# A change to a kernel

A Trainium2 kernel in raw Bass. Each change is traced through the code before it is run; then its result is given, and at the end why.

## The inputs

From the reference program:

~~~python
D_MODEL = 1024
BATCH = 1
SEQ = 512
DEPTH = 1
HEAD_DIM = 64
A_Q_HEADS = 6
A_KV_HEADS = 2
A_GROUPS = A_Q_HEADS // A_KV_HEADS
B_Q_HEADS = 6
B_KV_HEADS = 2
B_GROUPS = B_Q_HEADS // B_KV_HEADS
M_HEADS = 4
N_MEM = 256
GRID_W = 64
Q_BLOCK = 128
WINDOW = 128
ROPE_THETA = 10000.0
N_BRANCHES = 3
N_EXPERTS = 32
TOP_K = 4
D_EXPERT = D_MODEL
SWIGLU_ALPHA = 1.702
SWIGLU_LIMIT = 7.0
MOE_BLOCK = 128
EPS = 1e-6
A_Q = A_Q_HEADS * HEAD_DIM
A_KV = A_KV_HEADS * HEAD_DIM
B_Q = B_Q_HEADS * HEAD_DIM
B_KV = B_KV_HEADS * HEAD_DIM
M_Q = M_HEADS * HEAD_DIM
GATE_W = N_BRANCHES * D_MODEL
IN_WIDTH = A_Q + 2 * A_KV + B_Q + 2 * B_KV + M_Q + GATE_W
kernel_name = "hybrid_gated_gqa_window_memory_moe_encoder"
_drawn_inputs = setup_inputs
def setup_inputs(seed: int = 0) -> dict:
    key = jax.random.key(seed)
    ks = jax.random.split(key, 24)
    f32 = jnp.float32
    w = lambda k, shape, fan_in: jax.random.normal(k, shape, f32) * fan_in ** -0.5
    gain = lambda k, shape: 1.0 + 0.02 * jax.random.normal(k, shape, f32)
    small = lambda k, shape, sc: sc * jax.random.normal(k, shape, f32)
    L = DEPTH
    return {
        "x": jax.random.normal(ks[0], (BATCH, SEQ, D_MODEL), f32),
        "mem": jax.random.normal(ks[1], (BATCH, N_MEM, D_MODEL), f32),
        "norm_mix": gain(ks[2], (L, D_MODEL)),
        "w_in": w(ks[3], (L, D_MODEL, IN_WIDTH), D_MODEL),
        "q_norm_a": gain(ks[4], (L, HEAD_DIM)),
        "k_norm_a": gain(ks[5], (L, HEAD_DIM)),
        "sink_b": small(ks[6], (L, B_Q_HEADS), 0.5),
        "norm_mem": gain(ks[7], (L, D_MODEL)),
        "w_mem_kv": w(ks[8], (L, D_MODEL, 2 * M_Q), D_MODEL),
        "w_branch_a": w(ks[9], (L, A_Q, D_MODEL), A_Q),
        "w_branch_b": w(ks[10], (L, B_Q, D_MODEL), B_Q),
        "w_branch_m": w(ks[11], (L, M_Q, D_MODEL), M_Q),
        "w_out": w(ks[12], (L, D_MODEL, D_MODEL), D_MODEL),
        "norm_ffn": gain(ks[13], (L, D_MODEL)),
        "w_router": w(ks[14], (L, D_MODEL, N_EXPERTS), D_MODEL),
        "b_router": small(ks[15], (L, N_EXPERTS), 0.01),
        "w_gate_up": w(ks[16], (L, N_EXPERTS, D_MODEL, 2 * D_EXPERT), D_MODEL),
        "b_gate_up": small(ks[17], (L, N_EXPERTS, 2 * D_EXPERT), 0.02),
        "w_down": w(ks[18], (L, N_EXPERTS, D_EXPERT, D_MODEL), D_EXPERT),
        "b_down": small(ks[19], (L, N_EXPERTS, D_MODEL), 0.02),
        "norm_final": gain(ks[20], (D_MODEL,)),
    }
def setup_inputs(seed=0):
    import zlib
    import numpy as np
    out = dict(_drawn_inputs(seed))
    spreads = {}
    factors = {'norm_mix': 3.018,
     'q_norm_a': 6.422,
     'k_norm_a': 7.023,
     'sink_b': 61.576,
     'norm_mem': 5.471,
     'b_gate_up': 18.361,
     'b_down': 21.312,
     'norm_final': 8.678,
     'norm_ffn': 4.428,
     'b_router': 6.634}
    for name, (base, spread) in spreads.items():
        noise = np.random.default_rng([zlib.crc32(name.encode()), seed]).standard_normal(out[name].shape)
        drawn = base * np.exp(spread * noise) if base else spread * noise
        out[name] = __import__('jax').numpy.asarray(drawn.astype(out[name].dtype))
    for name, factor in factors.items():
        out[name] = (out[name] * factor).astype(out[name].dtype)
    return out
~~~

## The kernel

This version passes the check below. Parts that the changes do not touch are left out, as marked.

~~~python
from contextlib import ExitStack
import numpy as np
import concourse.bass as bass
from concourse import mybir
ALU = mybir.AluOpType
ACT = mybir.ActivationFunctionType
AX_X = mybir.AxisListType.X
F32 = mybir.dt.float32
F32R = mybir.dt.float32r
BF16 = mybir.dt.bfloat16
I32 = mybir.dt.int32
U32 = mybir.dt.uint32
P = 128
D = 1024
SEQ = 512
TB = SEQ // P
KD = D // P
N_MEM = 256
# ... lines 19 to 25 left out
SCALE = HD ** -0.5
MASKED = -1e30
N_EXP = 32
TOP_K = 4
ALPHA = 1.702
LIMIT = 7.0
SLOTS = 96
# ... lines 33 to 36 left out
CHOICES = TB * TOP_K
# ... lines 38 to 41 left out
COLS = 512
UNIT = KD * COLS
W_ROPE = 4 * TB * HD
def constants():
# ... lines 46 to 63 left out
    before = (p[:, None] < p[None, :]).astype(np.float32)
    counter = np.broadcast_to(p[None, :].astype(np.float32), (P, P))
# ... lines 66 to 69 left out
class Tally:
    def __init__(self, eng, sem, start=0):
        self.eng, self.sem, self.n = eng, sem, start
# ... lines 73 to 75 left out
    def link(self, ins):
        self.inc(ins)
        self.eng.wait_ge(self.sem, self.n)
def encoder_kernel(nc, x, mem, norm_mix, w_in, q_norm_a, k_norm_a, sink_b, norm_mem, w_mem_kv,
# ... lines 80 to 82 left out
    with ctx:
        KIB = 1024
        base = -(-nc.sbuf_base // 32) * 32
        ctx.enter_context(nc.sbuf_tensor("whole_sbuf", [P, (nc.sbuf_usable_end - base - 64) // 4], F32))
        def sb(name, shape, dt, at):
            return nc.alloc_sbuf_tensor_at(name, shape, dt, offset=base + at)
        def sem(name):
            return ctx.enter_context(nc.semaphore(name))
# ... lines 91 to 126 left out
        def small(name, shape, dt):
            nonlocal at
            t = sb(name, shape, dt, at)
            size = int(np.prod(shape[1:])) * (2 if dt == BF16 else 4)
            at += -(-size // 32) * 32
            return t
# ... lines 133 to 144 left out
        head_max = small("head_max", [P, 2, TB], F32)
        neg_max = small("neg_max", [P, 2, TB], F32)
        row_sum = small("row_sum", [P, 2, TB], F32)
# ... lines 148 to 154 stand in the diff
        cols = sb("cols", [P, 8], F32, 206 * KIB + 1024)
        ident_b = sb("ident_b", [P, P], BF16, 206 * KIB + 1056)
        ones = sb("ones", [P, P], F32, 206 * KIB + 1312)
        at = 112 * KIB
        x2_t = small("x2_t", [P, KD, P], F32)
        router_w = small("router_w", [P, KD, N_EXP], F32)
        router_g = small("router_g", [P, KD, N_EXP], F32)
        router_b = small("router_b", [P, N_EXP], F32)
        before = small("before", [P, P], F32)
        logits = small("logits", [P, TB, N_EXP], F32)
# ... lines 165 to 168 left out
        top_e = small("top_e", [P, TB, TOP_K], F32)
        top_sum = small("top_sum", [P, TB], F32)
        top_inv = small("top_inv", [P, TB], F32)
        one_hot = small("one_hot", [P, TB, N_EXP, TOP_K], F32)
        place_hot = sb("place_hot", [P, TB, N_EXP, TOP_K], F32, 112 * KIB)
        chosen = small("chosen", [P, TB, N_EXP], F32)
        chosen_sum = small("chosen_sum", [P, TB + 1, N_EXP], F32)
        count_gt = small("count_gt", [P, MOST_BLOCKS, N_EXP], F32)
        blocks = small("blocks", [P, N_EXP], F32)
        blocks_end = small("blocks_end", [P, 3, N_EXP], F32)
        blocks_start = small("blocks_start", [P, 3, N_EXP], F32)
# ... lines 180 to 182 left out
        place = small("place", [P, TB, N_EXP], F32)
# ... lines 184 to 187 left out
        dest_vals = small("dest_vals", [P, CHOICES, 2], F32)
        rank_0 = small("rank_0", [P, TB], F32)
        slot_hot_0 = small("slot_hot_0", [P, TB, SLOTS], F32)
        assert at <= 128 * KIB
# ... lines 192 to 197 stand in the diff
        h_w = [sb(f"h_w{i}", [P, 2 * D], F32R, at * KIB) for i, at in enumerate((0, 8, 16, 24, 128, 136, 112, 120))]
        xt_hi = sb("xt_hi", [P, KD, SLOTS], F32R, 160 * KIB)
        xt_lo = sb("xt_lo", [P, KD, SLOTS], F32R, 163 * KIB)
        xg = [sb(f"xg{i}", [SLOTS, D], F32, (166 + 4 * i) * KIB) for i in range(2)]
        at_hi = sb("at_hi", [P, KD, SLOTS], F32R, 174 * KIB)
        at_lo = sb("at_lo", [P, KD, SLOTS], F32R, 177 * KIB)
        sg_sb = sb("sg_sb", [SLOTS, D], F32, 180 * KIB)
        act_sb = sb("act_sb", [SLOTS, D], F32, 184 * KIB)
        y_sb = sb("y_sb", [SLOTS, D], F32, 188 * KIB)
# ... lines 207 to 209 left out
        mark_act = small("mark_act", [1, 1], F32)
        mark_pool = small("mark_pool", [1, 1], F32)
        y_gate = small("y_gate", [SLOTS, 2], F32)
# ... lines 213 to 215 left out
        slot_gates = small("slot_gates", [SLOTS, NJ], F32)
        no_rows = small("no_rows", [SLOTS, 1], I32)
        gather_row = small("gather_row", [SLOTS, 2], I32)
# ... lines 219 to 225 stand in the diff
        xf = sb("xf", [P, TB, D], F32, 96 * KIB)
# ... lines 227 to 232 stand in the diff
        x_in = [sem(f"x_in{t}") for t in range(TB)]
        mem_in = sem("mem_in")
        const_in = sem("const_in")
# ... lines 236 to 316 left out
        slots_ready = sem("slots_ready")
        xg_in = [sem(f"xg_in{i}") for i in range(2)]
        x_ps = sem("x_ps")
# ... lines 320 to 326 stand in the diff
        gs_ready = sem("gs_ready")
        act_ready = sem("act_ready")
        at_ps = sem("at_ps")
# ... lines 330 to 332 left out
        gate_kept = sem("gate_kept")
        added = sem("added")
        marked = sem("marked")
        rows_kept = sem("rows_kept")
        xf_in = [sem(f"xf_in{t}") for t in range(TB)]
        fgain_in = sem("fgain_in")
        fsq_done = sem("fsq_done")
# ... lines 340 to 366 left out
        BANK = [0 if u == 3 else 4 * (u % 2) for u in range(18)]
# ... lines 368 to 399 left out
        WIDTH = {"m": N_MEM, "a": SEQ, "b": 3 * P}
        PAIRS = (GROUPS, M_HEADS // 2, GROUPS)
# ... lines 402 to 427 left out
        def _(sp):
# ... lines 429 to 443 left out
            for h in range(8):
                gain = q_norm_a if h < N_Q else k_norm_a
                sp.dma_start(head_gain[:, h, :], gain.to_broadcast([P, HD])).then_inc(rope_in, 16)
            sp.dma_start(sinks[:], sink_b.to_broadcast([P, N_Q])).then_inc(rope_in, 16)
# ... lines 448 to 453 left out
            sp.dma_start(ffn_gain[:], norm_ffn.to_broadcast([P, D])).then_inc(router_in, 16)
            sp.wait_ge(gemm_ps, GEMMS[16])
            sp.dma_start(router_w[:], w_router[0].rearrange("(k p) e -> p k e", p=P)).then_inc(router_in, 16)
            sp.dma_start(router_b[:], b_router.to_broadcast([P, N_EXP])).then_inc(router_in, 16)
# ... lines 458 to 473 left out
            sp.dma_start(h2_rows[SEQ:SEQ + SLOTS, :], x[0, 0:SLOTS, :]).then_inc(rows_out, 16)
# ... lines 475 to 486 left out
            with sp.Fori(0, pairs_but_one) as i:
                for b in range(2):
                    e_gu = sp.value_load(job_table[0:1, 0, bass.ds(i * 2 + b + 1, 1)], min_val=0, max_val=N_EXP - 1)
                    e_dn = sp.value_load(job_table[0:1, 0, bass.ds(i * 2 + b, 1)], min_val=0, max_val=N_EXP - 1)
# ... lines 491 to 496 left out
            e_last = [sp.value_load(job_table[0:1, 0, bass.ds(pairs_but_one * 2 + b, 1)], min_val=0, max_val=N_EXP - 1) for b in range(2)]
            for p in range(PARTS + DN_PARTS):
# ... lines 499 to 501 left out
                    load_gu(e_last[1], m, p)
                else:
# ... lines 504 to 510 stand in the diff
                sp.wait_ge(out_ready, t + 1)
                sp.dma_start(out[0, t * P:(t + 1) * P, :], xf[:, t, :]).then_inc(out_done, 16)
            sp.wait_ge(out_done, 16 * TB)
        @block.scalar
        def _(act):
# ... lines 516 to 518 left out
            act.dma_start(counter[:], fixed[:, P:2 * P]).then_inc(const_in, 16)
            act.dma_start(cols[:], fixed[:, 2 * P:2 * P + 8]).then_inc(const_in, 16)
            for n in range(2):
                for k in range(n * KD // 2, (n + 1) * KD // 2):
                    act.wait_ge(tr_ps, k + 1)
                    nc.scalar.activation(h_hi[:, k, :], ps[:, k, :], ACT.Identity, scale=gains[:, k:k + 1]).then_inc(h_hi_done, 1)
                split_high(act, 0, (n,))
            for t in range(TB):
                act.wait_ge(x_in[t], 16)
                nc.scalar.activation(x_squares[:, t, :], x_sb[:, t, :], ACT.Square, accum_out=row_ss[:, t:t + 1]).then_inc(sq_done, 1)
            split_high(act, 1)
            act.wait_ge(mem_in, 16 * MB)
            for t in range(MB):
                nc.scalar.activation(mem_squares[:, t, :], mem_sb[:, t, :], ACT.Square,
                                     accum_out=row_ss[:, 4 + t:5 + t]).then_inc(sq_done, 1)
            act.wait_ge(ms_ready, 1)
            nc.scalar.activation(row_rt[:, 0:6], row_ms[:, 0:6], ACT.Sqrt).then_inc(rt_ready, 1)
            act.wait_ge(rstd_ready, 1)
            def take_mem():
                for q in range(KD // 2):
                    act.wait_ge(tr_ps, KD + q + 1)
                    for k in (2 * q, 2 * q + 1):
                        ins = nc.scalar.activation(mem_hi[:, k, :], ps[:, 4 + q, (k % 2) * N_MEM:(k % 2 + 1) * N_MEM], ACT.Identity,
                                                   scale=gains[:, KD + k:KD + k + 1])
# ... lines 543 to 558 left out
            nc.scalar.activation(head_rt[:], head_ss[:], ACT.Sqrt).then_inc(rt_ready, 1)
# ... lines 560 to 563 left out
            def prepare(b):
                for j in range(PAIRS[b]):
                    act.wait_ge(qk_ps, PREP_BANKS[b] + j + 1)
                    nc.scalar.activation(q_t[0:HD, j, :], ps[0:HD, 4 + j, :], ACT.Copy).then_inc(qk_low, 1)
                act.wait_ge(qk_ps, PREP_BANKS[b + 1])
                nc.scalar.activation(k_t[:], ps[:, 4 + PAIRS[b], :], ACT.Copy).then_inc(qk_low, 1)
            def exps(n):
                kind = HEADS[n][0]
                w = WIDTH[kind]
                for half in range(2):
                    act.wait_ge(max_ready, 2 * n + half + 1)
                    for qb in range(2 * half, 2 * half + 2):
                        if n:
                            act.wait_ge(pt_ps, TB * (n - 1) + qb + 1)
                        nc.scalar.activation(probs[:, qb, 0:w], ps[:, qb, 0:w], ACT.Exp, bias=neg_max[:, n % 2, qb:qb + 1],
                                             scale=SCALE, accum_out=row_sum[:, n % 2, qb:qb + 1]).then_inc(exp_done, 1)
# ... lines 580 to 593 left out
            def take_y(n):
                half, chunk = HEADS[n][2:]
                act.wait_ge(y_ps, n + 1)
                nc.scalar.activation(y_t[HD * half:HD * (half + 1), chunk, :], ps[HD * half:HD * (half + 1), 6 + n % 2, :],
                                     ACT.Copy).then_inc(y_done, 1)
# ... lines 599 to 618 left out
            nc.scalar.activation(y_hi[:], y_t[:], ACT.Copy).then_inc(y_hi_done, 1)
            def take_merged(ks):
                for k in ks:
                    act.wait_ge(mt_ps, k + 1)
                    nc.scalar.activation(h_hi[:, k, :], ps[:, k, :], ACT.Copy).then_inc(m_hi_done, 1)
            for i in range(6):
                g = 4 + 2 * i
                for t in range(TB):
# ... lines 627 to 629 left out
                    nc.scalar.activation(gate_sb[:, t, :], ps[:, t, :], ACT.Sigmoid, scale=row_rstd[:, t:t + 1]).then_inc(gate_done, 1)
# ... lines 631 to 635 left out
            def square(t):
# ... lines 637 to 639 left out
                nc.scalar.activation(ps[:, 2:4, :], x2[:, t, :].rearrange("p (a n) -> p a n", a=2), ACT.Square,
                                     accum_out=row_ss[:, t:t + 1]).then_inc(sq2_done, 1)
            def root(t):
                act.wait_ge(ms2_ready, t + 1)
                nc.scalar.activation(row_rt[:, t:t + 1], row_ms[:, t:t + 1], ACT.Sqrt).then_inc(rt2_ready, 1)
            def take_x2(t):
# ... lines 646 to 648 left out
                nc.scalar.activation(x2_t[:, 4:8, :], ps[:, 1, :].rearrange("p (k m) -> p k m", k=4),
                                     ACT.Copy).then_inc(x2t_a, 1)
            def moe_high(i, m):
# ... lines 652 to 654 left out
                nc.scalar.activation(h_w[m % H_SLOTS][:], a_w[m % A_SLOTS][:], ACT.Copy).then_inc(wh_done, 1)
# ... lines 656 to 664 left out
            for t in range(TB):
                act.wait_ge(top_ready, t + 1)
                nc.scalar.activation(top_e[:, t, :], top_v[:, t, 0:TOP_K], ACT.Exp, bias=top_neg[:, t:t + 1],
                                     accum_out=top_sum[:, t:t + 1]).then_inc(top_exp, 1)
            def of_two_banks(n):
# ... lines 670 to 677 stand in the diff
            def take_act(j):
                act.wait_ge(at_ps, j + 1)
                nc.scalar.activation(at_hi[:].rearrange("p (h k) m -> p h (k m)", h=2), of_two_banks(6), ACT.Copy).then_inc(at_hi_done, 1)
            def sigmoid(j, between=None):
                nc.scalar.activation(sg_sb[:].rearrange("p (h n) -> p h n", h=2), ps[0:SLOTS, 0:2, :], ACT.Relu, bias=limits[0:SLOTS, 0:1],
                                     scale=-1.0).then_inc(under_limit, 1)
# ... lines 684 to 686 left out
                nc.scalar.activation(sg_sb[:], sg_sb[:], ACT.Sigmoid, bias=limits[0:SLOTS, 1:2], scale=-ALPHA).then_inc(sg_ready, 1)
            def keep_gate(j, b):
                nc.scalar.activation(y_gate[:, b:b + 1], slot_gates[:, bass.ds(j, 1)], ACT.Copy).then_inc(gate_kept, 1)
            def take_y(j, b):
                act.wait_ge(gate_kept, j + 1)
                act.wait_ge(added, j * 16 + 16)
                nc.scalar.activation(y_sb[:].rearrange("p (h n) -> p h n", h=2), ps[0:SLOTS, 4:6, :], ACT.Copy,
                                     scale=y_gate[:, b:b + 1]).then_inc(y_ready, 1)
            for m in (3, 4, 5):
                moe_high(0, m)
            act.wait_ge(limits_ready, 1)
            nc.scalar.activation(mark_act[:], ones[0:1, 0:1], ACT.Copy).then_inc(y_ready, 1)
# ... lines 699 to 706 stand in the diff
                    name_gu(1)
                if p == KD - 1:
                    wait_part(act, 0, KD - 1)
# ... lines 710 to 713 left out
            with act.Fori(0, pairs_but_one) as i:
                for b in range(2):
                    j = i * 2 + b
                    for p in range(PARTS):
# ... lines 718 to 720 left out
                            wait_part(act, i, stream(b, p))
                            sigmoid(j + 1)
                        if p == KD + 1:
# ... lines 724 to 730 stand in the diff
                    take_y(j, b)
            for p in range(KD):
                if p == 2:
                    take_act(pairs_but_one * 2)
                if p == KD - 1:
                    wait_part(act, pairs_but_one, stream(0, p))
# ... lines 737 to 757 stand in the diff
            pool.dma_start(band[:, 0:2, :], fixed[:, 3 * P + 8:5 * P + 8].rearrange("p (a n) -> p a n", a=2)).then_inc(band_in, 16)
            pool.dma_start(ident_b[:], fixed[:, 0:P]).then_inc(band_in, 16)
# ... lines 760 to 766 stand in the diff
                    pool.dma_start(bias_f[N_EXP * g:N_EXP * (g + 1), :], bias).then_inc(bias_in, 16)
                pool.wait_ge(bias_in, 48 * (n + 1))
                def to_parts(rows):
                    step.link(nc.gpsimd.tensor_copy(part[rows, :], bias_f[rows, :]))
                def take_off(rows):
                    step.link(nc.gpsimd.tensor_tensor(bias_f[rows, :], bias_f[rows, :], part[rows, :], ALU.subtract))
# ... lines 773 to 779 left out
            def mark(n):
                pool.wait_ge(marked, n)
                nc.gpsimd.tensor_tensor(mark_sb[:], ones[0:1, 0:1], ones[0:1, 0:1], ALU.mult).then_inc(marked, 1)
            def keep_row(row, j):
                nc.gpsimd.tensor_tensor(row, slot_rows[:, bass.ds(j, 1)], no_rows[:], ALU.add).then_inc(rows_kept, 1)
            def gather(s, rows):
                nc.gpsimd.indirect_dma_start(out=xg[s][:], out_offset=None, in_=h2_rows,
                                             in_offset=bass.IndirectOffsetOnAxis(ap=rows, axis=0)).then_inc(xg_in[s], 16)
            def add_rows(s):
                nc.gpsimd.indirect_dma_start(out=x_rows, out_offset=bass.IndirectOffsetOnAxis(ap=sum_row[:, s:s + 1], axis=0),
                                             in_=y_sb[:], in_offset=None, compute_op=ALU.add).then_inc(added, 16)
            pool.dma_start(x_rows[SEQ:SEQ + SLOTS, :], x[0, 0:SLOTS, :]).then_inc(added, 16)
# ... lines 792 to 798 left out
            for g in range(3):
                nc.gpsimd.memset(expert_gu[N_EXP * g:N_EXP * g + 1, :], 1.0).then_inc(first_expert, 1)
# ... lines 801 to 808 left out
            nc.gpsimd.tensor_tensor(job_vals[:, :, 1, :], job_hots[:], spread(dest_vals[:, :, 1], NJ), ALU.mult).then_inc(vals_ready, 1)
# ... lines 810 to 813 left out
            keep_row(gather_row[:, 0:1], 2)
            pool.wait_ge(rows_kept, 1)
            gather(0, gather_row[:, 0:1])
            pairs_but_one = pool.value_load(job_table[0:1, 1, 1:2], min_val=MIN_PAIRS - 1, max_val=NJ // 2 - 1)
            def scatter(j, b):
                pool.wait_ge(y_ready, j + 2)
                pool.wait_ge(added, j * 16 + 16)
                mark(j * 3 + 4)
                add_rows(b)
            with pool.Fori(0, pairs_but_one) as i:
                for b in range(2):
                    j = i * 2 + b
                    pool.wait_ge(x_ps, j + 2)
                    mark(j * 3 + 2)
                    keep_row(gather_row[:, 1 - b:2 - b], j + 3)
                    keep_row(sum_row[:, b:b + 1], j)
                    pool.wait_ge(rows_kept, j * 2 + 3)
                    mark(j * 3 + 3)
# ... lines 832 to 844 stand in the diff
            step = Tally(dve, dve_chain)
            dve.wait_ge(tr_ps_gain, 1)
            nc.vector.tensor_copy(gains[:], ps[:, 0, 0:3 * KD]).then_inc(gains_ready, 1)
            dve.wait_ge(gains_ready, 1)
            for n in range(2):
                for k in range(n * KD // 2, (n + 1) * KD // 2):
                    dve.wait_ge(h_hi_done, k + 1)
                    nc.vector.scalar_tensor_tensor(out=h_lo[:, k, :], in0=ps[:, k, :], scalar=gains[:, k:k + 1],
                                                   in1=h_hi[:, k, :].bitcast(F32), op0=ALU.mult, op1=ALU.subtract).then_inc(h_lo_done, 1)
# ... lines 854 to 856 left out
            nc.vector.tensor_scalar(row_ms[:, 0:6], row_ss[:, 0:6], 1.0 / D, EPS, ALU.mult, ALU.add).then_inc(ms_ready, 1)
            dve.wait_ge(rt_ready, 1)
            nc.vector.reciprocal(row_rstd[:, 0:6], row_rt[:, 0:6]).then_inc(rstd_ready, 1)
            for q in range(KD // 2):
                dve.wait_ge(h_hi_done, KD + q + 1)
                for k in (2 * q, 2 * q + 1):
                    ins = nc.vector.scalar_tensor_tensor(out=mem_lo[:, k, :], in0=ps[:, 4 + q, (k % 2) * N_MEM:(k % 2 + 1) * N_MEM],
                                                         scalar=gains[:, KD + k:KD + k + 1], in1=mem_hi[:, k, :].bitcast(F32),
                                                         op0=ALU.mult, op1=ALU.subtract)
# ... lines 866 to 871 left out
            nc.vector.tensor_scalar(head_ss[:], head_ss[:], 1.0 / HD, EPS, ALU.mult, ALU.add).then_inc(ms_ready, 1)
# ... lines 873 to 900 left out
            nc.vector.tensor_scalar(sinks8[:], sinks[:].rearrange("p (h a) -> p h a", a=1).to_broadcast([P, N_Q, TB]), 1.0 / SCALE, None,
                                    ALU.mult).then_inc(rope_done, 1)
# ... lines 903 to 1005 left out
            def choose(t):
# ... lines 1007 to 1011 left out
                ins = nc.vector.tensor_tensor(chosen_sum[:, t + 1, :], chosen_sum[:, t, :], chosen[:, t, :], ALU.add)
# ... lines 1013 to 1039 left out
            nc.vector.tensor_tensor(slot_hot_0[:], counter[:, 1:SLOTS + 1].rearrange("p (a s) -> p a s", a=1).to_broadcast([P, TB, SLOTS]),
                                    rank_0[:].rearrange("p (t a) -> p t a", a=1).to_broadcast([P, TB, SLOTS]), ALU.is_equal).then_inc(hot_0_ready, 1)
# ... lines 1042 to 1045 left out
            nc.vector.scalar_tensor_tensor(out=gather_row[:, 0:1], in0=row_miss_0[:], scalar=-1.0, in1=ps[0:SLOTS, 2, 0:1],
                                           op0=ALU.add, op1=ALU.add).then_inc(row_0_ready, 1)
# ... lines 1048 to 1052 left out
            for g in range(3):
                nc.vector.tensor_tensor(blocks_start[:, g, :], blocks_end[:, g, :], blocks[:], ALU.subtract).then_inc(blocks_ready, 1)
# ... lines 1055 to 1061 left out
            nc.vector.tensor_tensor(job_hot[:], job_ge[:], job_lt[:], ALU.mult).then_inc(hot_ready, 1)
            for t in range(TB):
                step.inc(nc.vector.tensor_tensor(place_hot[:, t, :, :], one_hot[:, t, :, :],
                                                 place[:, t, :].rearrange("p (e k) -> p e k", k=1).to_broadcast([P, N_EXP, TOP_K]), ALU.mult))
            dve.wait_ge(hot_ps, 1)
            step.link(nc.vector.tensor_copy(job_table[0:1, 0, 0:NJ], ps[0:1, 3, 0:NJ]))
            nc.vector.memset(table_end[:], 0.0).then_inc(table_ready, 1)
            for t in range(TB):
                step.inc(nc.vector.tensor_reduce(dest[:, t * TOP_K:(t + 1) * TOP_K], place_hot[:, t, :, :].rearrange("p e k -> p k e"), AX_X, ALU.add))
            dve.wait_ge(hot_ready, 1)
            nc.vector.tensor_copy(job_hot_b[:], job_hot[:]).then_inc(hot_b_ready, 1)
            dve.wait_ge(dve_chain, step.n)
            step.link(nc.vector.tensor_scalar(dest_job[:], dest[:], 1.0 / SLOTS, 0.5 / SLOTS - 0.5, ALU.mult, ALU.add))
            step.link(nc.vector.tensor_copy(dest_jobf[:], dest_job[:]))
            step.inc(nc.vector.scalar_tensor_tensor(out=dest_slot[:], in0=dest_jobf[:], scalar=-float(SLOTS), in1=dest[:],
                                                    op0=ALU.mult, op1=ALU.add))
            dve.wait_ge(top_exp, TB)
            step.link(nc.vector.reciprocal(top_inv[:], top_sum[:]))
            step.inc(nc.vector.tensor_tensor(dest_vals[:, :, 1].rearrange("p (t k) -> p t k", t=TB), top_e[:],
                                             top_inv[:].rearrange("p (t a) -> p t a", a=1).to_broadcast([P, TB, TOP_K]), ALU.mult))
            def number_hots():
                dve.wait_ge(dve_chain, step.n)
                dve.wait_ge(rows_out, 16 * (1 + 2 * TB))
                nc.vector.tensor_tensor(job_hots[:], counter[:, 0:NJ].rearrange("p (a j) -> p a j", a=1).to_broadcast([P, CHOICES, NJ]),
# ... lines 1086 to 1091 stand in the diff
                step.link(nc.vector.tensor_scalar(row_miss[:], ps[0:SLOTS, 5, 0:NJ], 0.0, cols[0:SLOTS, 4:5], ALU.is_equal, ALU.mult))
                nc.vector.scalar_tensor_tensor(out=slot_rows[:], in0=row_miss[:], scalar=-1.0, in1=ps[0:SLOTS, 5, 0:NJ],
                                               op0=ALU.add, op1=ALU.add).then_inc(slots_ready, 1)
            def low_xt(j):
                dve.wait_ge(xt_hi_done, j + 1)
                nc.vector.tensor_tensor(xt_lo[:].rearrange("p (h k) m -> p h (k m)", h=2), ps[:, 6:8, 0:4 * SLOTS],
                                        xt_hi[:].bitcast(F32).rearrange("p (h k) m -> p h (k m)", h=2), ALU.subtract).then_inc(xt_lo_done, 1)
            def low_act(j):
                dve.wait_ge(at_hi_done, j + 1)
                nc.vector.tensor_tensor(at_lo[:].rearrange("p (h k) m -> p h (k m)", h=2), ps[:, 6:8, 0:4 * SLOTS],
                                        at_hi[:].bitcast(F32).rearrange("p (h k) m -> p h (k m)", h=2), ALU.subtract).then_inc(at_lo_done, 1)
            def clamp(j):
                nc.vector.tensor_scalar(act_sb[:].rearrange("p (h n) -> p h n", h=2), ps[0:SLOTS, 2:4, :], LIMIT, -LIMIT,
                                        ALU.min, ALU.max).then_inc(l_ready, 1)
            def activate(j):
                dve.wait_ge(sg_ready, j + 1)
                sg = sg_sb[:].rearrange("p (h n) -> p h n", h=2)
                nc.vector.scalar_tensor_tensor(out=sg, in0=ps[0:SLOTS, 0:2, :], scalar=LIMIT, in1=sg,
                                               op0=ALU.min, op1=ALU.mult).then_inc(gs_ready, 1)
                dve.wait_ge(l_ready, j + 1)
                dve.wait_ge(gs_ready, j + 1)
                nc.vector.scalar_tensor_tensor(out=act_sb[:], in0=act_sb[:], scalar=1.0, in1=sg_sb[:],
                                               op0=ALU.add, op1=ALU.mult).then_inc(act_ready, 1)
# ... lines 1115 to 1126 left out
            nc.vector.tensor_scalar(y_sb[:].rearrange("p (h n) -> p h n", h=2), ps[0:SLOTS, 0:2, :], LIMIT, None, ALU.min).then_inc(gs_ready, 1)
# ... lines 1128 to 1130 left out
            dve.wait_ge(gs_ready, 1)
            step.link(nc.vector.tensor_tensor(sg_sb[:], sg_sb[:], y_sb[:], ALU.mult))
            dve.wait_ge(l_ready, 1)
            nc.vector.scalar_tensor_tensor(out=act_sb[:], in0=act_sb[:], scalar=1.0, in1=sg_sb[:],
                                           op0=ALU.add, op1=ALU.mult).then_inc(act_ready, 1)
# ... lines 1136 to 1152 left out
            for p in range(KD + 1):
# ... lines 1154 to 1156 left out
                    wait_part(dve, pairs_but_one, stream(0, p))
                    clamp(pairs_but_one * 2 + 1)
                if p == KD:
# ... lines 1160 to 1173 stand in the diff
                nc.tensor.matmul(bank, hi, w_hi, start=start, stop=False)
                nc.tensor.matmul(bank, hi, w_lo, start=False, stop=False)
                return nc.tensor.matmul(bank, lo, w_hi, start=False, stop=stop)
            def gemm(u, hi, lo, free, ks=None, ready=None, between=None):
# ... lines 1178 to 1180 left out
                h_w, l_w = kview(wh[u % 2], n_k, COLS), kview(wl[u % 2], n_k, COLS)
                for t in range(UNIT_TB[u]):
                    free(t)
                    for k in ks:
# ... lines 1185 to 1191 left out
                        last = three(ps[:, BANK[u] + t, :], hi[:, k, m], lo[:, k, m], h_w[:, k, :], l_w[:, k, :], k == 0, k == n_k - 1)
                    if ks[-1] == n_k - 1:
                        last.then_inc(gemm_ps, 1)
            def turn(bank, col, src):
                n = src.shape[0]
                return nc.tensor.transpose(ps[0:src.shape[1], bank, col:col + n], src, ident[0:n, 0:n])
            pe.wait_ge(ident_in, 16)
            pe.wait_ge(gains_in, 48)
            turn(0, 0, gain_rows[:]).then_inc(tr_ps_gain, 1)
# ... lines 1201 to 1206 left out
            for t in range(TB):
                pe.wait_ge(x_in[t], 16)
                for k in range(KD):
                    last = turn(k, t * P, x_sb[:, t, k * P:(k + 1) * P])
                    if t == TB - 1:
                        last.then_inc(tr_ps, 1)
# ... lines 1213 to 1216 left out
            for k in range(KD):
                for t in range(MB):
                    last = turn(4 + k // 2, (k % 2) * N_MEM + t * P, mem_sb[:, t, k * P:(k + 1) * P])
                if k % 2:
                    last.then_inc(tr_ps, 1)
            gemm(1, h_hi, h_lo, lambda t: pe.wait_ge(h_lo_done, KD + t + 1))
            gemm(2, h_hi, h_lo, lambda t: pe.wait_ge(proj_done, t + 1))
            def prepare(n):
# ... lines 1225 to 1233 left out
                for j in range(PAIRS[b]):
                    for t in range(TB):
                        last = turn(4 + j, t * P, proj[:, t, q0 + j * P:q0 + (j + 1) * P])
                    last.then_inc(qk_ps, 1)
                for c in range(4):
                    src = kv_mem[:, c % 2, (c // 2) * P:(c // 2 + 1) * P] if k0 is None else proj[:, c, k0:k0 + P]
                    last = turn(4 + PAIRS[b], c * P, src)
                last.then_inc(qk_ps, 1)
            def scores(n, qb):
# ... lines 1243 to 1254 left out
                if kind == "b":
# ... lines 1256 to 1260 left out
                    last = nc.tensor.matmul(ps[:, qb, 2 * P:3 * P], ident_b[:], band[:, 1 if qb < TB - 1 else 2, :],
                                            start=False, stop=True, skip_group_check=True)
                else:
                    keys = k_t[:, (chunk - 6) * N_MEM:(chunk - 5) * N_MEM] if kind == "m" else k_t[:]
                    last = nc.tensor.matmul(ps[:, qb, 0:WIDTH[kind]], q_b, keys, start=True, stop=True)
                last.then_inc(score_ps, 1)
            def turn_probs(n, qb):
# ... lines 1268 to 1272 left out
                for c in range(hi - lo):
                    last = turn(4 + qb % 2, c * P, probs[:, qb, (off + c) * P:(off + c + 1) * P])
                last.then_inc(pt_ps, 1)
            def times_v(n):
# ... lines 1277 to 1284 left out
                for qb in range(TB):
                    pe.wait_ge(pt_done, TB * n + qb + 1)
                    lo, hi = window(qb)[:2] if kind == "b" else (0, len(v))
                    for c in range(lo, hi):
                        last = nc.tensor.matmul(ps[:, 6 + n % 2, qb * P:(qb + 1) * P], v[c], probs_t[:, c, qb * P:(qb + 1) * P],
# ... lines 1290 to 1305 left out
            def turn_merged(ks, free):
                if ks[0]:
                    pe.wait_ge(merge_done, 4 * TB)
                for k in ks:
                    free(k)
                    for t in range(TB):
                        last = turn(k, t * P, merged[:, t, k * P:(k + 1) * P])
# ... lines 1313 to 1334 left out
            def turn_x2(t):
# ... lines 1336 to 1339 left out
                for k in range(KD):
                    last = turn(k // 4, (k % 4) * P, x2[:, t, k * P:(k + 1) * P])
                last.then_inc(x2t_ps, 1)
            def route(t):
# ... lines 1344 to 1346 left out
                for k in range(KD):
                    last = nc.tensor.matmul(ps[:, 4 + t, 0:N_EXP], x2_t[:, k, :], router_g[:, k, :], start=k == 0, stop=k == KD - 1)
                last.then_inc(lg_ps, 1)
# ... lines 1350 to 1368 left out
            for t in range(TB):
                last = nc.tensor.matmul(ps[0:SLOTS, 2, 0:TOP_K], slot_hot_0[:, t, :], dest_vals[:, t * TOP_K:(t + 1) * TOP_K, 0],
                                        start=t == 0, stop=t == TB - 1)
            last.then_inc(row_0_ps, 1)
            stay_awake(4)
            pe.wait_ge(blocks_ready, 3)
            turn(1, 0, blocks_end[:].rearrange("p g e -> p (g e)"))
            turn(1, P, blocks_start[:].rearrange("p g e -> p (g e)")).then_inc(blocks_ps, 1)
            stay_awake(3)
            pe.wait_ge(hot_ready, 1)
            nc.tensor.matmul(ps[0:1, 3, 0:NJ], cols[0:N_EXP, 6:7], job_hot[0:N_EXP, :], start=True, stop=True).then_inc(hot_ps, 1)
            stay_awake(4)
            def slot_tables(k):
                if k == 4:
                    pe.wait_ge(vals_ready, 1)
                    for c in range(CHOICES):
# ... lines 1385 to 1390 stand in the diff
                last.then_inc(x_ps, 1)
            def turn_act(j):
                pe.wait_ge(act_ready, j + 1)
                for k in range(KD):
                    last = turn(6 + k // 4, (k % 4) * SLOTS, act_sb[:, k * P:(k + 1) * P])
                last.then_inc(at_ps, 1)
            def gate_up(i, j, m0, between):
                pe.wait_ge(expert_gu_ready, j + 1)
                for n in range(4):
                    nc.tensor.matmul(ps[0:SLOTS, n, :], expert_gu[:], bias_gu[:, n * COLS:(n + 1) * COLS], start=True, stop=False)
                pe.wait_ge(xt_lo_done, j + 1)
                for k in range(KD):
# ... lines 1403 to 1405 left out
                    for x_part in (xt_hi, xt_lo):
                        for n in range(4):
                            nc.tensor.matmul(ps[0:SLOTS, n, :], x_part[:, k, :], w_h[:, n * COLS:(n + 1) * COLS], start=False, stop=False)
                    wait_low(pe, i, m)
                    for n in range(4):
                        last = nc.tensor.matmul(ps[0:SLOTS, n, :], xt_hi[:, k, :], w_l[:, n * COLS:(n + 1) * COLS], start=False, stop=k == KD - 1)
# ... lines 1412 to 1421 stand in the diff
                    w_h, w_l = h_w[m % H_SLOTS], l_w[m % A_SLOTS]
                    wait_high(pe, i, m)
                    for k in range(2):
# ... lines 1425 to 1431 stand in the diff
                            last = nc.tensor.matmul(ps[0:SLOTS, 4 + n, :], at_hi[:, 2 * q + k, :], w_l[:, (2 * k + n) * COLS:(2 * k + n + 1) * COLS],
                                                    start=False, stop=q == DN_PARTS - 1 and k == 1)
                    last.then_inc(gemm_ps, 1)
# ... lines 1435 to 1442 left out
            with pe.Fori(0, pairs_but_one) as i:
                for b in range(2):
# ... lines 1445 to 1452 left out
                    pe.wait_ge(gs_ready, j + 1)
                    pe.wait_ge(l_ready, j + 1)
# ... lines 1455 to 1462 left out
                    turn_act(j + 1)
            pe.wait_ge(gs_ready, j + 1)
            pe.wait_ge(l_ready, j + 1)
# ... lines 1466 to 1471 stand in the diff
    import concourse.bacc as bacc
    from concourse.bass_utils import run_bass_kernel_spmd
# ... lines 1474 to 1480 left out
    out = nc.dram_tensor("out_x", (1, SEQ, D), F32, kind="ExternalOutput").ap()
# ... lines 1482 to 1484 left out
~~~

## The check

Each version is built for the chip and then run in the instruction-level simulator with its race detector on. The run must end, and the outputs must be finite and agree with the reference within bounds. A version can fail by a data race, a semaphore race, a deadlock, NaN or inf, wrong values, a read of memory that it has not written, or a refusal by the build. The simulator fills memory that was never written with NaN and refuses most reads of bytes that still belong to an earlier tile. The race detector takes semaphore waits and drains, with what follows from them, as order. Queue order serves between TensorE's matmuls and transposes, except in the row-tile case below; on another engine it does not order a compute instruction's write after an earlier compute instruction's read, whatever the distance. It also counts as data races, when nothing orders them, two engines on one PSUM bank and 32-partition quadrant, reads included; two matmuls from different row tiles of one tiling mode into one bank and quadrant; and two Pool instructions in which different Q7 cores both read or both write the same 16 partitions, the cores being counted from each operand's start partition. A wait on an engine's compute instruction covers its earlier compute instructions. Most reads of SBUF or PSUM bytes last written under another tensor's name are refused, padding included.

## Change 1, to the kernel above

~~~diff
--- before.py
+++ after.py
@@ -148,7 +148,7 @@
         sink_exp = small("sink_exp", [P, 2, TB], F32)
         row_inv = small("row_inv", [P, 2, TB], F32)
         assert at <= 200 * KIB
-        bias_down = sb("bias_down", [96, D], BF16, 200 * KIB)
+        gate_t = sb("gate_t", [N_EXP, SEQ], F32, 200 * KIB)
         bias_gu = sb("bias_gu", [96, 2 * D], BF16, 202 * KIB)
         ident = sb("ident", [P, P], F32, 206 * KIB)
         counter = sb("counter", [P, P], F32, 206 * KIB + 512)
@@ -192,6 +192,7 @@
         slot_hot = sb("slot_hot", [P, CHOICES, SLOTS], F32, 174 * KIB)
         job_vals = sb("job_vals", [P, CHOICES, 2, NJ], F32, 180 * KIB)
         job_hots = sb("job_hots", [P, CHOICES, NJ], F32, 187 * KIB)
+        gate_e = sb("gate_e", [P, TB, N_EXP], F32, 190 * KIB + 512)
         A_AT = (96, 104, 64, 72, 80, 88, 32, 40, 48, 56, 144, 152)
         a_w = [sb(f"a_w{i}", [P, 2 * D], F32, at * KIB) for i, at in enumerate(A_AT)]
         l_w = [sb(f"l_w{i}", [P, 2 * D], F32R, at * KIB) for i, at in enumerate(A_AT)]
@@ -219,7 +220,6 @@
         sum_row = small("sum_row", [SLOTS, 2], I32)
         job_hot_b = small("job_hot_b", [96, NJ], BF16)
         expert_gu = small("expert_gu", [96, SLOTS], BF16)
-        expert_dn = small("expert_dn", [96, SLOTS], BF16)
         row_miss = small("row_miss", [SLOTS, NJ], F32)
         row_miss_0 = small("row_miss_0", [SLOTS, 1], F32)
         assert at <= 196 * KIB
@@ -227,6 +227,13 @@
         final_gain = sb("final_gain", [P, D], F32, 202 * KIB)
         final_stat = sb("final_stat", [P, 4, TB], F32, 206 * KIB + 1824)
         f_ss, f_ms, f_rt, f_rstd = (final_stat[:, n, :] for n in range(4))
+        down_bias = sb("down_bias", [N_EXP, D], F32, 160 * KIB)
+        y_hi_last = sb("y_hi_last", [SLOTS, D], F32R, 170 * KIB)
+        y_lo_last = sb("y_lo_last", [SLOTS, D], F32R, 180 * KIB)
+        token_hot = sb("token_hot", [SLOTS, TB, P], F32R, 184 * KIB)
+        row_f = sb("row_f", [SLOTS, 1], F32, 186 * KIB)
+        xf_squares = sb("xf_squares", [P, D], F32, 0)
+        LAST_BANK = (0, 2, 6, 4)
         ps = ctx.enter_context(nc.psum_tensor("ps", [P, 8, 512], F32))
         h2_rows = nc.dram_tensor("h2_rows", (SEQ + SLOTS, D), F32).ap()
         x_rows = nc.dram_tensor("x_rows", (SEQ + SLOTS, D), F32).ap()
@@ -320,7 +327,16 @@
         xt_hi_done = sem("xt_hi_done")
         xt_lo_done = sem("xt_lo_done")
         expert_gu_ready = sem("expert_gu_ready")
-        expert_dn_ready = sem("expert_dn_ready")
+        gate_e_ready = sem("gate_e_ready")
+        gate_t_ps = sem("gate_t_ps")
+        gate_t_ready = sem("gate_t_ready")
+        down_bias_in = sem("down_bias_in")
+        y_hi_ready = sem("y_hi_ready")
+        y_lo_ready = sem("y_lo_ready")
+        row_f_ready = sem("row_f_ready")
+        token_hot_ready = sem("token_hot_ready")
+        last_ps = sem("last_ps")
+        xf_ready = sem("xf_ready")
         under_limit = sem("under_limit")
         sg_ready = sem("sg_ready")
         l_ready = sem("l_ready")
@@ -504,7 +520,8 @@
                     load_dn(e_last[(p - KD) // DN_PARTS], m, (p - KD) % DN_PARTS)
             wait_part(sp, pairs_but_one, stream(0, KD - 1))
             sp.dma_start(final_gain[:], norm_final.rearrange("(a n) -> a n", a=1).to_broadcast([P, D])).then_inc(fgain_in, 16)
-            sp.wait_ge(added, pairs_but_one * 32 + 48)
+            sp.dma_start(down_bias[:], b_down[0]).then_inc(down_bias_in, 16)
+            sp.wait_ge(added, pairs_but_one * 32 + 32)
             for t in range(TB):
                 sp.dma_start(xf[:, t, :], x_rows[t * P:(t + 1) * P, :]).then_inc(xf_in[t], 16)
             for t in range(TB):
@@ -670,8 +687,6 @@
                 return ps[:, n:n + 2, 0:4 * SLOTS]
             def name_gu(j):
                 nc.scalar.activation(expert_gu[:], job_hot_b[:, bass.ds(j, 1)].to_broadcast([96, SLOTS]), ACT.Copy).then_inc(expert_gu_ready, 1)
-            def name_dn(j):
-                nc.scalar.activation(expert_dn[:], job_hot_b[:, bass.ds(j, 1)].to_broadcast([96, SLOTS]), ACT.Copy).then_inc(expert_dn_ready, 1)
             def take_xt(j):
                 act.wait_ge(x_ps, j + 1)
                 nc.scalar.activation(xt_hi[:].rearrange("p (h k) m -> p h (k m)", h=2), of_two_banks(6), ACT.Copy).then_inc(xt_hi_done, 1)
@@ -699,8 +714,11 @@
             take_xt(0)
             act.wait_ge(table_ready, 1)
             act.wait_ge(vals_ready, 1)
+            act.wait_ge(gate_e_ready, 1)
             for m in (6, 7):
                 moe_high(0, m)
+            act.wait_ge(gate_t_ps, 1)
+            nc.scalar.activation(gate_t[:], ps[0:N_EXP, 4, :], ACT.Copy).then_inc(gate_t_ready, 1)
             for p in range(KD):
                 if p == 1:
                     act.wait_ge(hot_b_ready, 1)
@@ -724,7 +742,6 @@
                             take_xt(j + 2)
                         moe_high(i, stream(b, p) + H_LEAD)
                         if p == 0:
-                            name_dn(j)
                             keep_gate(j, b)
                         if p == 1:
                             name_gu(j + 2)
@@ -737,21 +754,27 @@
                     sigmoid(pairs_but_one * 2 + 1)
                 moe_high(pairs_but_one, stream(0, p) + H_LEAD)
                 if p == 0:
-                    name_dn(pairs_but_one * 2)
                     keep_gate(pairs_but_one * 2, 0)
             wait_part(act, pairs_but_one, stream(0, PARTS - 1))
-            name_dn(pairs_but_one * 2 + 1)
             take_act(pairs_but_one * 2 + 1)
             take_y(pairs_but_one * 2, 0)
             keep_gate(pairs_but_one * 2 + 1, 1)
+            nc.scalar.activation(mark_act[:], ones[0:1, 0:1], ACT.Sqrt).then_inc(gate_kept, 1)
+            act.wait_ge(gate_kept, pairs_but_one * 2 + 3)
             wait_part(act, pairs_but_one, stream(0, PARTS + DN_PARTS - 1))
-            take_y(pairs_but_one * 2 + 1, 1)
-            for t in range(TB):
-                act.wait_ge(xf_in[t], 16)
-                nc.scalar.activation(ps[:, 2 * t:2 * t + 2, :], xf[:, t, :].rearrange("p (a n) -> p a n", a=2), ACT.Square,
-                                     accum_out=f_ss[:, t:t + 1]).then_inc(fsq_done, 1)
+            nc.scalar.activation(y_hi_last[:].rearrange("p (h n) -> p h n", h=2), ps[0:SLOTS, 4:6, :], ACT.Copy,
+                                 scale=y_gate[:, 1:2]).then_inc(y_hi_ready, 1)
+            def root_of_sum(t):
                 act.wait_ge(fms_ready, t + 1)
                 nc.scalar.activation(f_rt[:, t:t + 1], f_ms[:, t:t + 1], ACT.Sqrt).then_inc(frt_ready, 1)
+            for t in range(TB):
+                act.wait_ge(xf_ready, t + 1)
+                if t:
+                    act.wait_ge(fsq_done, t)
+                nc.scalar.activation(xf_squares[:], xf[:, t, :], ACT.Square, accum_out=f_ss[:, t:t + 1]).then_inc(fsq_done, 1)
+                if t:
+                    root_of_sum(t - 1)
+            root_of_sum(TB - 1)
         @block.gpsimd
         def _(pool):
             step = Tally(pool, pool_chain)
@@ -760,7 +783,7 @@
             nc.gpsimd.memset(ones[:], 1.0)
             nc.gpsimd.memset(band[:, 2, :], MASKED).then_inc(ones_ready, 1)
             nc.gpsimd.memset(q_t[:], 0.0).then_inc(q_zero, 1)
-            bias_pieces = [(bias_gu[:, 0:D], b_gate_up[0][:, 0:D]), (bias_gu[:, D:2 * D], b_gate_up[0][:, D:2 * D]), (bias_down[:], b_down[0])]
+            bias_pieces = [(bias_gu[:, 0:D], b_gate_up[0][:, 0:D]), (bias_gu[:, D:2 * D], b_gate_up[0][:, D:2 * D])]
             pool.wait_ge(y_ps, NH)
             for n, (part, bias) in enumerate(bias_pieces):
                 for g in range(3):
@@ -832,13 +855,13 @@
                     gather(1 - b, gather_row[:, 1 - b:2 - b])
                     scatter(j, b)
             for b in range(2):
-                j = pairs_but_one * 2 + b
-                mark(j * 3 + 2)
-                keep_row(sum_row[:, b:b + 1], j)
-                pool.wait_ge(rows_kept, pairs_but_one * 4 + 2 + b)
-                mark(j * 3 + 3)
-                scatter(j, b)
-            pool.wait_ge(added, pairs_but_one * 32 + 48)
+                keep_row(sum_row[:, b:b + 1], pairs_but_one * 2 + b)
+            pool.wait_ge(rows_kept, pairs_but_one * 4 + 3)
+            j = pairs_but_one * 2
+            mark(j * 3 + 2)
+            mark(j * 3 + 3)
+            scatter(j, 0)
+            pool.wait_ge(added, pairs_but_one * 32 + 32)
             pool.wait_ge(xg_in[0], pairs_but_one * 16 + 32)
         @block.vector
         def _(dve):
@@ -1086,6 +1109,9 @@
                                         dest_jobf[:].rearrange("p (c a) -> p c a", a=1).to_broadcast([P, CHOICES, NJ]), ALU.is_equal).then_inc(hots_ready, 1)
                 nc.vector.tensor_tensor(slot_hot[:], counter[:, 0:SLOTS].rearrange("p (a j) -> p a j", a=1).to_broadcast([P, CHOICES, SLOTS]),
                                         dest_slot[:].rearrange("p (c a) -> p c a", a=1).to_broadcast([P, CHOICES, SLOTS]), ALU.is_equal).then_inc(hots_ready, 1)
+                step.link(nc.vector.tensor_tensor(place_hot[:], one_hot[:], dest_vals[:, :, 1].rearrange("p (t e k) -> p t e k", t=TB, e=1)
+                                                  .to_broadcast([P, TB, N_EXP, TOP_K]), ALU.mult))
+                nc.vector.tensor_reduce(gate_e[:], place_hot[:], AX_X, ALU.add).then_inc(gate_e_ready, 1)
             def take_slots():
                 dve.wait_ge(slots_ps, 1)
                 step.inc(nc.vector.tensor_copy(slot_gates[:], ps[0:SLOTS, 5, NJ:2 * NJ]))
@@ -1160,14 +1186,38 @@
                     activate(pairs_but_one * 2 + 1)
                 moe_low(pairs_but_one, stream(0, p) + LOW_LEAD)
             low_act(pairs_but_one * 2 + 1)
+            dve.wait_ge(at_ps, pairs_but_one * 2 + 2)
+            dve.wait_ge(rows_kept, pairs_but_one * 4 + 3)
+            nc.vector.tensor_copy(row_f[:], sum_row[:, 1:2]).then_inc(row_f_ready, 1)
+            dve.wait_ge(row_f_ready, 1)
+            for t in range(TB):
+                nc.vector.tensor_scalar(token_hot[:, t, :], counter[0:SLOTS, :], float(t * P), row_f[:, 0:1], ALU.add,
+                                        ALU.is_equal).then_inc(token_hot_ready, 1)
+            dve.wait_ge(y_hi_ready, 1)
+            nc.vector.scalar_tensor_tensor(out=y_lo_last[:].rearrange("p (h n) -> p h n", h=2), in0=ps[0:SLOTS, 4:6, :], scalar=y_gate[:, 1:2],
+                                           in1=y_hi_last[:].bitcast(F32).rearrange("p (h n) -> p h n", h=2), op0=ALU.mult,
+                                           op1=ALU.subtract).then_inc(y_lo_ready, 1)
             dve.wait_ge(fgain_in, 16)
-            for t in range(TB):
+            def add_last(t):
+                dve.wait_ge(xf_in[t], 16)
+                dve.wait_ge(last_ps, t + 1)
+                v = xf[:, t, :].rearrange("p (h n) -> p h n", h=2)
+                nc.vector.tensor_tensor(v, v, ps[:, LAST_BANK[t]:LAST_BANK[t] + 2, :], ALU.add).then_inc(xf_ready, 1)
+            def mean(t):
                 dve.wait_ge(fsq_done, t + 1)
                 nc.vector.tensor_scalar(f_ms[:, t:t + 1], f_ss[:, t:t + 1], 1.0 / D, EPS, ALU.mult, ALU.add).then_inc(fms_ready, 1)
+            def norm(t):
                 dve.wait_ge(frt_ready, t + 1)
                 step.link(nc.vector.reciprocal(f_rstd[:, t:t + 1], f_rt[:, t:t + 1]))
                 nc.vector.scalar_tensor_tensor(out=xf[:, t, :], in0=xf[:, t, :], scalar=f_rstd[:, t:t + 1], in1=final_gain[:],
                                                op0=ALU.mult, op1=ALU.mult).then_inc(out_ready, 1)
+            add_last(0)
+            add_last(1)
+            for t in range(TB):
+                mean(t)
+                if t + 2 < TB:
+                    add_last(t + 2)
+                norm(t)
         @block.tensor
         def _(pe):
             def three(bank, hi, lo, w_hi, w_lo, start, stop):
@@ -1385,6 +1435,10 @@
                         last = nc.tensor.matmul(ps[0:SLOTS, 5, 0:2 * NJ], slot_hot[:, c, :], job_vals[:, c, :, :].rearrange("p v j -> p (v j)"),
                                                 start=c == 0, stop=c == CHOICES - 1)
                     last.then_inc(slots_ps, 1)
+                    pe.wait_ge(gate_e_ready, 1)
+                    for t in range(TB):
+                        last = turn(4, t * P, gate_e[:, t, :])
+                    last.then_inc(gate_t_ps, 1)
             def turn_tokens(s):
                 for k in range(KD):
                     last = turn(6 + k // 4, (k % 4) * SLOTS, xg[s][:, k * P:(k + 1) * P])
@@ -1412,10 +1466,7 @@
                     last.then_inc(gemm_ps, 1)
                     between(k)
             def down(i, j, m0, between):
-                pe.wait_ge(expert_dn_ready, j + 1)
                 pe.wait_ge(y_ready, j + 1)
-                for n in range(2):
-                    nc.tensor.matmul(ps[0:SLOTS, 4 + n, :], expert_dn[:], bias_down[:, n * COLS:(n + 1) * COLS], start=True, stop=False)
                 pe.wait_ge(at_lo_done, j + 1)
                 for q in range(DN_PARTS):
                     m = m0 + q
@@ -1425,7 +1476,7 @@
                         for a_part in (at_hi, at_lo):
                             for n in range(2):
                                 nc.tensor.matmul(ps[0:SLOTS, 4 + n, :], a_part[:, 2 * q + k, :], w_h[:, (2 * k + n) * COLS:(2 * k + n + 1) * COLS],
-                                                 start=False, stop=False)
+                                                 start=q == 0 and k == 0 and a_part is at_hi, stop=False)
                     wait_low(pe, i, m)
                     for k in range(2):
                         for n in range(2):
@@ -1466,6 +1517,27 @@
             gate_up(pairs_but_one, j + 1, stream(0, 0), last_act_but_one)
             down(pairs_but_one, j, stream(0, KD), last_act_of_all)
             down(pairs_but_one, j + 1, stream(0, PARTS), lambda q: None)
+            def down_biases(t):
+                for n in range(2):
+                    nc.tensor.matmul(ps[:, LAST_BANK[t] + n, :], gate_t[:, t * P:(t + 1) * P], down_bias[:, n * COLS:(n + 1) * COLS],
+                                     start=True, stop=False)
+            def last_rows(t):
+                for y_part in (y_hi_last, y_lo_last):
+                    for n in range(2):
+                        last = nc.tensor.matmul(ps[:, LAST_BANK[t] + n, :], token_hot[:, t, :], y_part[:, n * COLS:(n + 1) * COLS],
+                                                start=False, stop=y_part is y_lo_last)
+                last.then_inc(last_ps, 1)
+            pe.wait_ge(gate_t_ready, 1)
+            pe.wait_ge(down_bias_in, 16)
+            pe.wait_ge(gs_ready, pairs_but_one * 2 + 2)
+            pe.wait_ge(l_ready, pairs_but_one * 2 + 2)
+            down_biases(0)
+            pe.wait_ge(token_hot_ready, TB)
+            pe.wait_ge(y_lo_ready, 1)
+            for t in range(TB):
+                last_rows(t)
+                if t + 1 < TB:
+                    down_biases(t + 1)
 _INS = ["x", "mem", "norm_mix", "w_in", "q_norm_a", "k_norm_a", "sink_b", "norm_mem", "w_mem_kv", "w_branch_a", "w_branch_b",
         "w_branch_m", "w_out", "norm_ffn", "w_router", "b_router", "w_gate_up", "b_gate_up", "w_down", "b_down", "norm_final"]
 def kernel(**inputs):
~~~

### Trace

1. The hunks in order.
 - `bias_down` becomes `gate_t` (200 KiB, [32, 512] F32, 2 KiB). `gate_e` is added at 190.5 KiB and `expert_dn` is dropped.
 - New late tiles: `down_bias` 160, `y_hi_last` 170, `y_lo_last` 180, `token_hot` 184, `row_f` 186, `xf_squares` 0 KiB; also `LAST_BANK` and ten semaphores.
 - SP loads `down_bias` and waits for `added` at 32p+32 instead of 32p+48 (p = `pairs_but_one`).
 - ScalarE loses `name_dn`, waits for `gate_e_ready` and `gate_t_ps`, copies bank 4 to `gate_t`, writes `y_hi_last`, and squares into `xf_squares`.
 - Pool prepares two bias pieces. Its epilogue keeps both `sum_row` columns first, then marks and scatters once.
 - VectorE builds `gate_e`, `row_f`, `token_hot`, `y_lo_last`, and adds PSUM into `xf`.
 - TensorE turns `gate_e` into bank 4, starts `down` without a bias matmul, and runs `down_biases` and `last_rows`.

2. Gate table space. `job_vals` fills 180 to 187 KiB with 128·NJ bytes if NJ is 56, and `job_hots` then takes 3584 bytes, ending at 190.5 KiB. `gate_e` takes 512 bytes to 191. `y_sb` (188 to 192) covers it, but its first shown VectorE write reads banks 0 and 1 after the first `gate_up`, whose TensorE queue holds the `gate_e` transposes. Those bytes are free in time.

3. Is `place_hot` still intact while reused? Its earlier reduction is under the chain, and `number_hots` begins with `dve.wait_ge(dve_chain, step.n)`. The product uses `step.link`, so the reduction waits for it. `h_w[6]` at 112 KiB overwrites it in `moe_high(0, 6)`, now after `act.wait_ge(gate_e_ready, 1)`. The index order t, k of `dest_vals` matches `one_hot`. Three free dims and one partition dim fit the three 3-D patterns of the instruction.

4. Can `act.wait_ge(gate_t_ps, 1)` close a cycle? TensorE reaches `slot_tables(4)` as the callback of the first `gate_up` if it is passed there, needing highs 0 to 4. ScalarE has issued highs through 5 by then, and the lows for 0 to 4 need only those. `gate_e` follows the hots that ScalarE already required through `vals_ready`. The printed lines show no cycle. The call site is left out.

5. Bank 4: transposes fill 4·128 columns on 32 partitions, and ScalarE copies after `gate_t_ps`. The next `down(0)` waits for `at_lo_done`, which follows `at_hi_done`, later than the copy on ScalarE. The bank reuse is ordered.

6. `down` start flags: for q=0, k=0 and `at_hi`, n=0 and 1 start banks 4 and 5 once each; `at_lo` and every later product accumulates. That is sound.

7. Pool epilogue semaphores. Before the loop `rows_kept` is 1; each j adds 2, so it is 4p+1 after the loop. Two keeps give 4p+3, the value waited for. Marks for j=2p wait for 6p+2, 6p+3, 6p+4, continuing the count. `added` goes from 32p+16 to 32p+32. The counts fit.

8. Who still reads `sum_row` when the two keeps write it? Take p=1. Loop trip j=0: `keep_row(sum_row[:, 0:1], 0)`, then `add_rows(0)`. Trip j=1: `keep_row(sum_row[:, 1:2], 1)`, then `scatter(1, 1)` waits for `added >= 32`, which covers the initial DMA and scatter 0, and issues `add_rows(1)` with offsets from `sum_row[:, 1:2]`. The loop ends there.

9. The epilogue then issues `keep_row(sum_row[:, 0:1], 2)`. Its last reader is scatter 0, whose completion was waited for. Next comes `keep_row(sum_row[:, 1:2], 3)`, which overwrites the offsets of scatter 1. The count that shows scatter 1 complete, `added >= 48`, is waited for in `scatter(2, 0)`, later than this keep.

10. Does a mark cover that read instead? `mark(5 + 2)` for j=1 stands before `add_rows(1)`, and the next mark stands after both keeps. `rows_kept` is waited for only after the second keep is issued. `keep_row` itself contains no wait. Pool queue position does not order this keep's write after the earlier offset read under the stated check. The Trainium skill's GPSIMD page likewise says a Pool instruction does not hold back the next one across cores. The overwrite is unordered for any p of at least 1.

11. The removed loop shows what went away: for b=1 it kept column 1 only after `scatter(2p, 0)` had waited for `added >= 32p+16`, which includes scatter 2p-1. The hoist lost precisely that wait.

12. Does the earlier `xf` load hit live weights? It fills 96 to 112 KiB, slots 0 and 1 of `A_AT`. If the stream starts after the eight initial parts, the last `down` uses parts 20 to 23, slots 8 to 11 modulo 12, at 48, 56, 144 and 152 KiB. `stream` is left out, so this remains unproved, though the layout is compatible.

13. The late tiles: `down_bias` replaces `xt_hi`/`xt_lo` after `wait_part(sp, pairs_but_one, stream(0, KD - 1))`. `y_hi_last` lies over `xg[1]`, and the unused last gather targets `xg[0]` at 166. `token_hot` waits for `at_ps` of the last job, so `act_sb` is read out. `xf_squares` waits for `xf_ready`, behind all weight matmuls.

14. Last banks: 0/1 and 2/3 are guarded by `gs_ready` and `l_ready` at 2p+2; 6/7 by the last `at_lo_done`; 4/5 by `y_lo_ready`. ScalarE no longer writes its squares to PSUM. The one-hot comparison gives padded rows no token, as rows from 512 lie beyond t·P+127 = 511.

15. The forecast rests on steps 8 to 11: a `sum_row` column is rewritten beside the indirect DMA that reads it, with no wait between. It precedes any final value comparison. The remaining doubt is how the detector times the offset read of an indirect DMA. A data race is forecast.

Verdict before the run: it fails with a data race (chance of passing: 21 in 100).

### Result

The version failed with a data race.

~~~text
RaceCondition: Single-core race (core 0)
WRITE(sum_row_203) without proper synchronization with prior op READ(sum_row_203) that updates added to 496, but this WRITE only waited on added >= 480.
Prior Instruction I-1995 :  PL DMACopy out=[dt.float32@x_rows_set:[[1024, 608], [1, 1024]]] in=[dt.float32@y_sb_191_set:[[1024, 96], [1, 1024]], dt.int32@sum_row_203_set+1:[[2, 96], [1, 1]], R[Pool_last_index_1993]] queue=qPoolDynamic mode=Copy oob_is_err=True cce_op=AluOpType.add single_packet=False ant_dge_precooked=False  update:S[added]+=16
Current Instruction I-2005 :  PL TensorTensor out=[dt.int32@sum_row_203_set+1:[[2, 96], [1, 1]]] in=[dt.int32@slot_rows_199_set:R[Pool_tmp_2010][[55, 96], [1, 1]], dt.int32@no_rows_201_set:[[1, 96], [1, 1]]] op=AluOpType.add  update:S[rows_kept]++1
~~~

## Trying a fix

Steps 8 to 11 found this fault. With `pairs_but_one` at 15, prior I-1995 is `add_rows(1)` of job 29, raising `added` to 496, and current I-2005 is the hoisted `keep_row` on `sum_row[:, 1:2]`, which only has 480 behind it. The repair must wait for `pairs_but_one * 32 + 16` before that keep.

~~~diff
--- before.py
+++ after.py
@@ -855,4 +855,5 @@
                     gather(1 - b, gather_row[:, 1 - b:2 - b])
                     scatter(j, b)
+            pool.wait_ge(added, pairs_but_one * 32 + 16)
             for b in range(2):
                 keep_row(sum_row[:, b:b + 1], pairs_but_one * 2 + b)
~~~

The wait covers the offset read of every loop scatter before either column is rewritten; column 0 was already covered. `rows_kept`, `marked` and `added` keep their totals. No cycle appears: the awaited scatter needs only a `take_y` inside the loop, and the next increment of `added` is ordered after the wait. What remains is a second fault hidden behind the first, most likely in the late tiles, whose slots rest on the left-out `stream`, or in the rounding of the new sums. Chance of passing: 77 in 100.

The patched version passed the check.

The run confirms that the hoisted keep lacked only this wait; the patched version was not run on a chip. The patch cures the fault. It also holds back the keep of column 0, which 480 already covered, giving up its overlap with the last loop scatter; a wait between the two keeps would spare that. "needs only a `take_y` inside the loop" is false: `scatter` also waits for `added` and, in `mark`, for `marked`, both raised earlier.

## Why change 1 failed

The deciding rule: the check takes semaphore waits and drains, with what follows from them, as order, and an engine's queue order does not order its compute instruction's write after the read of a DMA that it issued earlier. Before the change, the keep of column 1 in the b=1 trip stood behind the wait for `added` in `scatter(j, 0)`. The failing version was not run on a chip, so harm there is not shown.

The trace in hindsight. Steps 8 to 11 found the missing wait, and the first run confirmed the pair.

The condition in step 2, "if NJ is 56", does not hold. The message shows `slot_rows` with row step 55, so NJ is 55: `job_vals` takes 7040 bytes and `job_hots` 3520, ending 64 bytes below `gate_e`. The conclusion of step 2 stands.

Steps 4 and 12 rest on left-out lines, the call site of `slot_tables` and `stream`. The patched version keeps those parts of the change, so the check found no fault there. The doubt in step 15 is settled for the checker: it held the offset read open until the DMA's `added` increment.

To carry over. When a write to a tile that an earlier DMA reads, its offsets included, is moved, check for each part of the tile which wait proves that the last DMA reading it is done, and whether that wait still precedes the write.
